# A change to a kernel

A Trainium2 kernel in raw Bass. Each change is traced through the code before it is run; then its result is given, and at the end why.

## The inputs

From the reference program:

~~~python
D_MODEL = 2048
BATCH = 1
SEQ = 256
DEPTH = 1
DEC_BATCH = 8
DEC_SEQ = 1
PAST_LEN = 1024
PAGE_SIZE = 128
N_HEADS = 8
HEAD_DIM = 64
V_DIM = 2 * HEAD_DIM
ATTN_QK = N_HEADS * 2 * HEAD_DIM
ATTN_WIDTH = N_HEADS * V_DIM
D_CONV = 1024
CONV_WIDTH = 3
D_FF = 5632
ROPE_THETA = 500000.0
ROT_DIM = HEAD_DIM // 4
Q_BLOCK = 128
LN_EPS = 1e-5
NEG_INF = -1e30
DEEPNORM_ALPHA = (2.0 * DEPTH) ** 0.25
DEEPNORM_BETA = (8.0 * DEPTH) ** -0.25
SPLIT_SIZES = (ATTN_QK, ATTN_QK, ATTN_WIDTH, D_CONV, D_CONV, D_CONV, D_MODEL, D_MODEL)
SPLIT_OFFSETS = [int(o) for o in np.cumsum(SPLIT_SIZES)[:-1]]
D_IN = int(sum(SPLIT_SIZES))
kernel_name = 'hybrid_diffattn_shortconv_macaron_deepnorm_step'
_drawn_inputs = setup_inputs
def setup_inputs(seed: int = 0) -> dict:
    key = jax.random.key(seed)
    ks = jax.random.split(key, 24)
    n_pages = PAST_LEN // PAGE_SIZE
    n_used = DEC_BATCH * n_pages
    n_pool = n_used + (n_used + 3) // 4
    def nrm(k, shape, scale):
        return jax.random.normal(k, shape, jnp.float32) * scale
    return {
        'x_prompt': nrm(ks[0], (BATCH, SEQ, D_MODEL), 1.0),
        'x_sample': nrm(ks[1], (DEC_BATCH, DEC_SEQ, D_MODEL), 1.0),
        'cache_k': nrm(ks[2], (DEPTH, n_pool, PAGE_SIZE, N_HEADS, V_DIM), 1.0),
        'cache_v': nrm(ks[3], (DEPTH, n_pool, PAGE_SIZE, N_HEADS, V_DIM), 1.0),
        'state_conv': nrm(ks[4], (DEPTH, DEC_BATCH, CONV_WIDTH - 1, D_CONV), 1.0),
        'page_table': jax.random.permutation(ks[5], n_pool)[:n_used].reshape(DEC_BATCH, n_pages).astype(jnp.int32),
        'ln_g': 1.0 + nrm(ks[6], (DEPTH, 3, D_MODEL), 0.02),
        'ln_b': nrm(ks[7], (DEPTH, 3, D_MODEL), 0.02),
        'ffn1_w_gate': nrm(ks[8], (DEPTH, D_MODEL, D_FF), D_MODEL ** -0.5),
        'ffn1_w_up': nrm(ks[9], (DEPTH, D_MODEL, D_FF), D_MODEL ** -0.5),
        'ffn1_w_down': nrm(ks[10], (DEPTH, D_FF, D_MODEL), D_FF ** -0.5 * DEEPNORM_BETA),
        'w_in': nrm(ks[11], (DEPTH, D_MODEL, D_IN), D_MODEL ** -0.5),
        'conv_w': nrm(ks[12], (DEPTH, CONV_WIDTH, D_CONV), CONV_WIDTH ** -0.5),
        'lambda_q1': nrm(ks[13], (DEPTH, HEAD_DIM), 0.1),
        'lambda_k1': nrm(ks[14], (DEPTH, HEAD_DIM), 0.1),
        'lambda_q2': nrm(ks[15], (DEPTH, HEAD_DIM), 0.1),
        'lambda_k2': nrm(ks[16], (DEPTH, HEAD_DIM), 0.1),
        'subln_g': 1.0 + nrm(ks[17], (DEPTH, V_DIM), 0.02),
        'w_attn_out': nrm(ks[18], (DEPTH, ATTN_WIDTH, D_MODEL), ATTN_WIDTH ** -0.5 * DEEPNORM_BETA),
        'w_conv_out': nrm(ks[19], (DEPTH, D_CONV, D_MODEL), D_CONV ** -0.5 * DEEPNORM_BETA),
        'w_o': nrm(ks[20], (DEPTH, D_MODEL, D_MODEL), D_MODEL ** -0.5 * DEEPNORM_BETA),
        'ffn2_w_gate': nrm(ks[21], (DEPTH, D_MODEL, D_FF), D_MODEL ** -0.5),
        'ffn2_w_up': nrm(ks[22], (DEPTH, D_MODEL, D_FF), D_MODEL ** -0.5),
        'ffn2_w_down': nrm(ks[23], (DEPTH, D_FF, D_MODEL), D_FF ** -0.5 * DEEPNORM_BETA),
    }
def setup_inputs(seed=0):
    import zlib
    import numpy as np
    out = dict(_drawn_inputs(seed))
    spreads = {}
    factors = {'lambda_q1': 7.841, 'lambda_k1': 8.0, 'lambda_q2': 7.725, 'lambda_k2': 8.0, 'subln_g': 8.0}
    for name, (base, spread) in spreads.items():
        noise = np.random.default_rng([zlib.crc32(name.encode()), seed]).standard_normal(out[name].shape)
        drawn = base * np.exp(spread * noise) if base else spread * noise
        out[name] = __import__('jax').numpy.asarray(drawn.astype(out[name].dtype))
    for name, factor in factors.items():
        out[name] = (out[name] * factor).astype(out[name].dtype)
    return out
~~~

## The kernel

This version passes the check below. Parts that the changes do not touch are left out, as marked.

~~~python
import itertools
from contextlib import ExitStack, contextmanager
import numpy as np
import concourse.bass as bass
from concourse import mybir
ALU = mybir.AluOpType
ACT = mybir.ActivationFunctionType
F32 = mybir.dt.float32
F32R = mybir.dt.float32r
I32 = mybir.dt.int32
AX = mybir.AxisListType.X
P = 128
D = 2048
T = 256
B = 8
N = T + B
F = 5632
HEADS, HD, VD = 8, 64, 128
DC = 1024
PAGE, PAGES = 128, 8
DT, FT, AT = D // P, F // P, DC // P
KC, MC = 2, 4
RING = 4
LEAD = 3
WARM = 10
WC = MC * P
ALPHA = 2.0 ** 0.25
# ... lines 28 to 38 stand in the diff
NEG = -1e30
ROT = 8
SLOTS = PAGES + 1
PT = 2
PAGE_SLOTS = 9
SEQS = 4
GROUPS = B // SEQS
HEAD_STATS = 22
LATE = DT - MC
# ... lines 48 to 54 left out
    def add(self, by=1):
# ... lines 56 to 82 left out
def program(nc, a, out):
    with ExitStack() as ctx:
        def sem(name):
            return ctx.enter_context(nc.semaphore(name))
# ... lines 87 to 120 left out
        ident = at("ident", [P, P])
        ones = at("ones", [P, P])
# ... lines 123 to 134 left out
        shift = at("shift", [P, N])
        mean_at = top
        mean = at("mean", [P, N])
        mean_sq = at("mean_sq", [P, N])
        rstd = at("rstd", [P, N])
# ... lines 140 to 190 left out
        sig_conv = at("sig_conv", [P, DT, N])
        q_bcast = at("q_bcast", [P, SEQS, DC], F32, g_at + DT * TILE - SEQS * DC * 4)
# ... lines 193 to 204 left out
        sig_attn = shifted("sig_attn", [P, DT, N], F32, c_at)
# ... lines 206 to 227 left out
        ps = ctx.enter_context(nc.psum_tensor("ps", [P, 8, 512], F32))
# ... lines 229 to 254 left out
        ln_first_sum = sem("ln_first_sum")
        ln_shifted = sem("ln_shifted")
        ln_squared = sem("ln_squared")
        ln_partial = sem("ln_partial")
        ln_sums = sem("ln_sums")
        ln_mean = sem("ln_mean")
        ln_mean_sq = sem("ln_mean_sq")
# ... lines 262 to 267 stand in the diff
        ln_out = sem("ln_out")
        y_from_act = sem("y_from_act")
        y_from_dve = sem("y_from_dve")
        y_from_pool = sem("y_from_pool")
        ln_mean_copied = sem("ln_mean_copied")
        raw_hi_ready = sem("raw_hi_ready")
        raw_ready = sem("raw_ready")
# ... lines 275 to 366 left out
        SOFTMAX = [K_MULT[PAGES_K // 2 - 1] + 2, K_MULT[-1] + 2]
# ... lines 368 to 392 left out
        def _(sp):
            n = Count()
            def chunk(w, k0, col):
                sp.wait_ge(w_lo_ready, n.add())
                s = (n.n - 1) % RING
                src = w[k0 * P:(k0 + KC) * P, bass.ds(col, WC)].rearrange("(k p) n -> p k n", p=P)
                sp.dma_start(w_raw[:, s], src).then_inc(w_landed[s], 16)
            def x_pair(i):
                two = slice(KC * i, KC * (i + 1))
                sp.dma_start(y_norm[:, two], a["x_t"][:, two]).then_inc(x_in[i], 16)
            def first_chunks(gate, up):
                n.add(2)
                for k in range(KC):
                    for s, w in enumerate((gate, up)):
                        sp.dma_start(w_raw[:, s, k], w[k * P:(k + 1) * P, 0:WC]
                                     ).then_inc(w_landed_first[s] if k == 0 else w_landed[s], 16)
            def ffn(gate, up, down, before=None):
# ... lines 410 to 419 left out
                with loop(sp, FFN_PAIRS - 1, (n, 2 * K_CH)) as i:
# ... lines 421 to 424 left out
            def out_pair(w, chunks, i, part=slice(None)):
                for p, c in [(p, c) for p in range(2) for c in range(chunks)][part]:
                    chunk(w, KC * c, i * (2 * WC) + p * WC)
            def out_proj(w, chunks):
                with loop(sp, OUT_PAIRS, (n, 2 * chunks)) as i:
                    out_pair(w, chunks, i)
            def page_numbers(order, first, count):
                return nc.values_load_multi_w_load_instructions(
                    page_ids[0:1, order, first:first + count], engines=[mybir.EngineType.SP],
                    min_val=0, max_val=a["cache_k"].shape[1] - 1)[1]
            def page(cache, number, i):
                slot = i % PAGE_SLOTS
                sp.dma_start(kv_ring[:, slot], cache[0, bass.ds(number, 1)].rearrange("a k h e -> (a k) (h e)")
                             ).then_inc(kv_landed[slot], 16)
            numbers = {}
            def pages(x):
                for i, (_, kind, n_) in enumerate(PAGE_ORDER):
                    if PAGE_LOAD[i] != x:
                        continue
                    if i == 0:
                        sp.wait_ge(page_ids_in, 32)
                        sp.wait_ge(ln_mean, 1)
# ... lines 447 to 449 left out
                    if i >= PAGE_SLOTS:
                        _, was, m = PAGE_ORDER[i - PAGE_SLOTS]
                        if was == "k":
                            sp.wait_ge(k_free, m + 1)
                        else:
                            sp.wait_ge(v_free, m // SEQS + 1)
# ... lines 456 to 464 left out
                    chunk(a[w][0], KC * c, col)
                    pages(x)
                    x += 1
            out_proj(a["w_attn_out"][0], A_CH)
            out_proj(a["w_o"][0], K_CH)
            ffn(a["ffn2_w_gate"][0], a["ffn2_w_up"][0], a["ffn2_w_down"][0])
            y_out = out["y_t"].rearrange("(t p) n -> p t n", p=P)
# ... lines 472 to 483 stand in the diff
            sp.wait_ge(conv_stored, 16 * 2)
        @block.gpsimd
        def _(pool):
            nc.gpsimd.memset(ones[:], 1.0).then_inc(made, 1)
            nc.gpsimd.memset(ident[:], 0.0).then_inc(made, 1)
            nc.gpsimd.memset(mask[:], 0.0).then_inc(made, 1)
            nc.gpsimd.memset(eps[:, 0:1], LN_EPS / ALPHA ** 2).then_inc(made, 1)
# ... lines 491 to 493 left out
            nc.gpsimd.affine_select(out=ident[:], in_=ident[:], compare_op=ALU.not_equal, fill=1.0, base=0,
# ... lines 495 to 513 left out
            def query(b):
                pool.dma_start(q_bcast[:, b % SEQS], q_scratch[b:b + 1].broadcast_to([P, DC])
                               ).then_inc(qb_landed[b % SEQS], 16)
            def gather_rotated(z):
                for half, c in itertools.product(range(2), range(2)):
                    first = c * HD + half * ROT
                    pool.dma_start(rot[c * HD:(c + 1) * HD, half], z[first:first + ROT, :, 0:T]).then_inc(rot_in, 16)
            def put_back(k, z):
                pool.wait_ge(roped, k)
                for half, c in itertools.product(range(2), range(2)):
                    first = c * HD + half * ROT
                    pool.dma_start(z[first:first + ROT, :, 0:T], rot[c * HD:(c + 1) * HD, half]).then_inc(rot_back, 16)
# ... lines 526 to 533 left out
            gather_rotated(z_k)
            for b in range(SEQS, B):
                pool.wait_ge(k_mult, PAGES * (b - SEQS + 1))
                query(b)
                if b == SEQS:
                    put_back(2, z_k)
            pool.wait_ge(ln_mean_copied, 1)
# ... lines 541 to 549 stand in the diff
        def _(pe):
            n = Count()
            uses = [Count(), Count()]
            def products(banks, s, m, k, hi, lo, kt, last):
                acc = ps[:, 4 * banks + m, 0:N]
                wh, wl = w_hi[:, s, k, m * P:(m + 1) * P], w_lo[:, s, k, m * P:(m + 1) * P]
                nc.tensor.matmul(acc, wh, hi[:, kt], start=(kt == 0), stop=False)
# ... lines 557 to 564 left out
            def panel_chunk(banks, hi, lo, c, chunks, ready=None, first_bank=None, last_bank=None, by_tile=True):
                pe.wait_ge(w_lo_ready, n.add() + RING)
                s = (n.n - 1) % RING
                if c == 0 and ready is not None:
                    for k in range(KC):
                        pe.wait_ge(*ready(k))
                        for m in range(MC):
                            if k == 0:
                                bank_free(banks, m, first_bank, last_bank)
                            mm = products(banks, s, m, k, hi, lo, k, False)
                    mm.then_inc(w_used, 1)
# ... lines 576 to 578 left out
                if c < chunks - 1 or not by_tile:
                    for k, m in itertools.product(range(KC), range(MC)):
# ... lines 581 to 583 left out
                        mm = products(banks, s, m, k, hi, lo, c * KC + k, last)
                        if last and m < MC - 1:
                            mm.then_inc(tile_done, 1)
                    mm.then_inc(w_used, 1)
                    return
                for m in range(MC):
                    for k in range(KC):
                        kt = c * KC + k
                        mm = products(banks, s, m, k, hi, lo, kt, kt == chunks * KC - 1)
                    mm.then_inc(w_used if m == MC - 1 else tile_done, 1)
# ... lines 594 to 600 left out
            def side_by_side(hi, lo, chunks, ready):
                for k in range(KC):
                    for s in range(2):
# ... lines 604 to 608 left out
                        for m in range(MC):
                            if k == 0:
                                bank_free(s, m, None, None)
                            mm = products(s, s, m, k, hi, lo, k, False)
                        if k == KC - 1:
                            mm.then_inc(w_used, 1)
# ... lines 615 to 617 left out
            def panel_by_tile(banks, hi, lo, chunks):
# ... lines 619 to 624 left out
                for m in range(MC):
                    for c, s in zip((chunks - 2, chunks - 1), slots):
                        for k in range(KC):
                            kt = c * KC + k
                            mm = products(banks, s, m, k, hi, lo, kt, kt == chunks * KC - 1)
                        if m == MC - 1:
                            mm.then_inc(w_used, 1)
                        elif c == chunks - 1:
                            mm.then_inc(tile_done, 1)
# ... lines 634 to 642 left out
            def first_panels(k):
                for banks, c in itertools.product(range(2), range(K_CH)):
# ... lines 645 to 649 left out
                    for m in range(MC):
# ... lines 651 to 653 left out
                        for kk in range(KC):
# ... lines 655 to 659 left out
                            mm = nc.tensor.matmul(acc, wl, hi, start=False, stop=(kt == DT - 1))
                        if m == MC - 1:
                            mm.then_inc(w_used, 1)
                        elif c == K_CH - 1:
                            mm.then_inc(tile_done, 1)
# ... lines 665 to 682 left out
            def all_features(bank, x, start, stop):
                return nc.tensor.matmul(ps[:, bank, 0:N], ones[:], x, start=start, stop=stop)
            def by_block(bank, x, start, stop):
                for j in range(BLOCKS):
                    mm = nc.tensor.matmul(ps[QUARTER * j:QUARTER * (j + 1), bank, 0:BLOCK], ones[:, 0:QUARTER],
                                          x[:, BLOCK * j:BLOCK * (j + 1)], start=start, stop=stop, skip_group_check=True)
                return mm
            def out_and_norm(k, hi, lo, chunks, ready=None):
# ... lines 691 to 697 left out
                if k < NORMS:
# ... lines 699 to 703 left out
                by_block(1, one_sum[:], True, False)
                pe.wait_ge(ln_squared, 7 * k - 1)
                by_block(2, y_norm[:, DT - 2], True, False)
                pe.wait_ge(out_of[1], uses[1](MC))
                by_block(1, y[:, DT - 1], False, True).then_inc(ln_sums, 1)
                pe.wait_ge(ln_partial, 2 * k)
                by_block(2, sq_sum[:], False, False)
# ... lines 711 to 721 stand in the diff
                                             z[:, t, j * P:(j + 1) * P], ident[:])
                mm.then_inc(turned, 1)
            def to_rows():
                nc.tensor.transpose(ps[0:ROWS, 4, 0:P], s_cols[:], ident[:]).then_inc(turned, 1)
            pe.sem_inc(w_used, RING)
            for banks in range(2):
                pe.sem_inc(out_of[banks], MC)
            pe.wait_ge(made, 1)
            for _ in range(WARM):
                nc.tensor.matmul(ps[:, 2 * MC - 1, 0:P], ones[:], ones[:], start=True, stop=True)
            ffn(1, 0, 1)
            first_panels(1)
            def prompt_scores(h):
# ... lines 735 to 742 left out
                for c in range(2):
                    q, k = z_q[c * HD:(c + 1) * HD, h], z_k[c * HD:(c + 1) * HD, h]
                    nc.tensor.matmul(ps[:, 4 + c, 0:P], q[:, 0:P], k[:, 0:P], start=True, stop=True)
                    mm = nc.tensor.matmul(ps[:, 4 + c, P:3 * P], q[:, P:T], k[:, 0:T], start=True, stop=True)
                mm.then_inc(sc_done, 1)
            def turn_attention(h):
                pe.wait_ge(at_ready, h + 1)
                for b in range(3):
                    mm = nc.tensor.transpose(ps[:, 4, b * P:(b + 1) * P], attn[:, b], ident[:])
                mm.then_inc(at_turned, 1)
# ... lines 753 to 758 left out
            def turn_out(i):
                pe.wait_ge(o_normed, i + 1)
                for k in range(len(NORMED[i]) * PT):
                    mm = nc.tensor.transpose(ps[:, 4 + k // 4, (k % 4) * P:(k % 4 + 1) * P],
                                             o_tok[:, k // PT, k % PT], ident[:])
                mm.then_inc(o_kept, 1)
            def page_values(step):
# ... lines 766 to 771 left out
                for half in range(2):
                    for k in range(SEQS):
                        at_page = PAD * (1 - g) + (k * SLOTS + j) * 2 * HEADS
                        rows = slice(k * P // SEQS, (k + 1) * P // SEQS)
                        mm = nc.tensor.matmul(ps[rows, 6 + half], s_flat[:, at_page:at_page + P // SEQS].bitcast(F32),
                                              kv_ring[:, slots[k], half * WC:(half + 1) * WC],
                                              start=(j == 0), stop=(j == PAGES - 1), skip_group_check=True)
                mm.then_inc(v_free, 1)
            def middle(x):
# ... lines 781 to 785 left out
                if x == LAMBDA_SUM:
                    pe.wait_ge(lam_prod_ready, 2)
                    nc.tensor.matmul(ps[:, 7, 0:2], ones[0:HD, :], lam_prod[:], start=True, stop=True).then_inc(lam_sum, 1)
# ... lines 789 to 806 left out
                for g in range(GROUPS):
                    turn, sums = SOFTMAX_BANKS[g]
                    if x == SOFTMAX[g] - 1:
# ... lines 810 to 812 left out
                        nc.tensor.transpose(ps[0:64, turn, 0:P], s_max[:], ident[:]).then_inc(ss_turned, 1)
                    if x == SOFTMAX[g] + 1:
                        pe.wait_ge(ss_diag, g + 1)
                        nc.tensor.matmul(ps[:, turn, 0:64], ones[0:64], s_diag[:], start=True, stop=True).then_inc(ss_bcast, 1)
                    if x == SOFTMAX[g] + 7:
                        pe.wait_ge(ss_sums, g + 1)
                        nc.tensor.matmul(ps[:, sums, 0:64], ones[:], s_max[:], start=True, stop=True).then_inc(ss_den, 1)
# ... lines 820 to 832 left out
                if x == BY_HEAD:
                    pe.wait_ge(sums_ready, 1)
                    for h in range(HEADS):
                        at_col = (h % MC) * (P - 1)
                        mm = nc.tensor.transpose(ps[:, 6 + h // MC, at_col:at_col + P], s_sums[:, h * VD:(h + 1) * VD], ident[:])
                    mm.then_inc(by_head, 1)
                if x == BY_HEAD + 3:
                    pe.wait_ge(os_square, 1)
                    nc.tensor.matmul(ps[:, 7, 0:B * HEADS], ones[:], o_sqs[:], start=True, stop=True).then_inc(os_sumsq, 1)
# ... lines 842 to 854 left out
        def _(sc):
# ... lines 856 to 859 left out
            def split_hi(times):
                for _ in range(times):
# ... lines 862 to 865 left out
                    nc.scalar.activation(w_hi[:, s], w_raw[:, s], ACT.Copy).then_inc(w_hi_ready, 1)
# ... lines 867 to 889 left out
            def hi_pair(k, i):
                if k == 0:
                    two = slice(KC * i, KC * (i + 1))
                    sc.wait_ge(x_in[i], 16)
                    nc.scalar.activation(x_hi[:, two], y_norm[:, two], ACT.Copy).then_inc(x_hi_ready, 1)
                    return
                for t in range(KC * i, KC * (i + 1)):
                    sc.wait_ge(ln_scaled, (k - 1) * DT + t + 1)
# ... lines 898 to 906 left out
            def raw_tiles(k, tiles):
                for t in tiles:
                    nc.scalar.activation(raw[:, raw_slot(t, 0), 0:N], y[:, t], ACT.Copy,
                                         scale=ln_g[:, k - 1, t:t + 1]).then_inc(raw_hi_ready, 1)
# ... lines 911 to 922 left out
            def h_high(i, done):
                sc.wait_ge(*done)
                nc.scalar.activation(h_hi[:, bass.ds(i * MC, MC)], hid[:], ACT.Copy).then_inc(h_hi_ready, 1)
# ... lines 926 to 949 left out
            def out_and_norm(k, chunks):
                split_hi(chunks + 4)
                sc.wait_ge(ln_shifted, 3 * k - 2)
                square(slice(0, MC))
                nc.scalar.activation(warm[:], eps[:, 1:2], ACT.Sqrt)
                if k < NORMS:
                    nc.scalar.activation(early_columns(0), early_gb(k), ACT.Copy).then_inc(raw_hi_ready, 1)
# ... lines 957 to 959 left out
                square(slice(MC, 2 * MC))
                if k < NORMS:
# ... lines 962 to 964 left out
                square(slice(2 * MC, 3 * MC))
                if k < NORMS:
                    raw_tiles(k, range(2 * MC, 3 * MC))
                split_hi(chunks - 1 if k < NORMS else chunks - 1 - LEAD)
# ... lines 969 to 971 left out
                for m in range(MC):
                    sc.wait_ge(out_of[1], out_n[1](m + 1 - MC))
                    square(slice(DT - MC + m, DT - MC + m + 1))
                if k < NORMS:
                    split_hi(1)
                    nc.scalar.activation(late_columns(0), late_gb(k), ACT.Copy).then_inc(raw_hi_ready, 1)
                    raw_tiles(k, range(LATE, DT))
                    split_hi(1)
                    sc.wait_ge(ln_mean, k)
                    nc.scalar.activation(mean_sq[:], mean[:], ACT.Square).then_inc(ln_mean_sq, 1)
                    split_hi(1)
                    sc.wait_ge(ln_var, k)
                    nc.scalar.activation(rstd[:], sq_sum[:], ACT.Sqrt, bias=eps[:, 0:1]).then_inc(ln_std, 1)
# ... lines 985 to 994 left out
                            split_hi(1)
                    split_hi(1)
                    return
                sc.wait_ge(ln_sums, 2 * k - 1)
                by_row = slice(0, BLOCKS * QUARTER)
                nc.scalar.activation(mean_sq[by_row, 0:BLOCK], ps[by_row, 1, 0:BLOCK], ACT.Square, scale=1.0 / D).then_inc(ln_mean_sq, 1)
# ... lines 1001 to 1014 stand in the diff
                sc.wait_ge(turned, k)
                nc.scalar.activation(dst, ps[:, bank:bank + 2].rearrange("p b n -> p (b n)"), ACT.Copy).then_inc(tok_ready, 1)
            def sample_rows(dst):
                k = tokens.n = tokens.n + 1
                sc.wait_ge(turned, k)
                nc.scalar.activation(dst, ps[0:ROWS, 4, 0:P], ACT.Copy).then_inc(tok_ready, 1)
# ... lines 1021 to 1038 left out
            def attention_turned(h):
                sc.wait_ge(at_turned, h + 1)
                nc.scalar.activation(attn_t[:], ps[:, 4, 0:3 * P].rearrange("p (b q) -> p b q", b=3),
                                     ACT.Copy).then_inc(att_ready, 1)
            def prompt_out(h):
                i = next(i for i, heads in enumerate(NORMED) if h in heads)
# ... lines 1045 to 1047 left out
                for part in range(2):
                    o = ps[:, 5, part * VD:(part + 1) * VD]
                    first = stats[:, h, 12 + 2 * part:13 + 2 * part]
                    nc.scalar.activation(o_tok[:, h - NORMED[i][0], part], o, ACT.Copy, scale=first)
                    nc.scalar.activation(o, o, ACT.Square, scale=first,
                                         accum_out=stats[:, h, 18 + part:19 + part]).then_inc(o_ready, 1)
            def out_of_panel(name, i):
                if name == "k":
                    take_out(0, K_CH, ACT.Copy, lambda m: z_k[:, MC * i + m])
                if name == "v":
                    take_out(0, K_CH, ACT.Copy, lambda m: z_v[:, MC * i + m])
                if name == "c":
# ... lines 1060 to 1064 left out
                    take_out(0, K_CH, ACT.Copy, lambda m: z_all[:, MC * i + m])
# ... lines 1066 to 1072 left out
            def sample_columns(z):
                nc.scalar.activation(s_cols[:].rearrange("p (b t) -> p t b", t=AT), z[:, :, T:N], ACT.Copy).then_inc(cols_ready, 1)
# ... lines 1075 to 1077 left out
            for x in range(LEAD, MIDDLE + LEAD):
# ... lines 1079 to 1086 left out
                if x - LEAD + 1 in ends:
                    out_of_panel(*PANELS[ends.index(x - LEAD + 1)][:2])
# ... lines 1089 to 1108 left out
                if x == V_TURN + LEAD + 1:
                    tokens(v_tok[:, 0], 4)
                    tokens(v_tok[:, 1], 6)
                    nc.scalar.activation(v_new[:], z_v[:, :, T:N], ACT.Copy).then_inc(v_new_ready, 1)
# ... lines 1113 to 1121 left out
                for i, heads in enumerate(NORMED):
                    if x == NORM[i]:
                        sc.wait_ge(o_ready, 2 * (heads[-1] + 1))
                        nc.scalar.activation(stats[:, heads[0]:heads[-1] + 1, 20:22], stats[:, heads[0]:heads[-1] + 1, 18:20],
                                             ACT.Sqrt, bias=eps[:, 1:2], scale=1.0 / VD).then_inc(o_std, 1)
                    if x == NORM[i] + LEAD + 2:
                        sc.wait_ge(o_kept, i + 1)
                        nc.scalar.activation(
                            o_all[:, heads[0]:heads[-1] + 1, 0:T],
                            ps[:, 4:6].rearrange("p b n -> p (b n)")[:, 0:len(heads) * T].rearrange("p (h n) -> p h n", n=T),
                            ACT.Copy, scale=subln[:]).then_inc(o_turned, 1)
                for g in range(GROUPS):
                    if x == SOFTMAX[g] + 7:
                        sc.wait_ge(ss_shift, g + 1)
                        nc.scalar.activation(scores[:, SEQS * g:SEQS * (g + 1)], scores[:, SEQS * g:SEQS * (g + 1)],
                                             ACT.Exp, scale=SCALE).then_inc(ss_exp, 1)
                    if x == SOFTMAX[g] + 12:
# ... lines 1139 to 1142 left out
                        nc.scalar.activation(s_split[:, :, :, 0], s_attn(g), ACT.Copy).then_inc(ss_hi, 1)
# ... lines 1144 to 1147 left out
                for half in range(2):
                    if x == CONV + 20 + half:
                        sc.wait_ge(conv_done, half + 1)
                        four = slice(MC * half, MC * (half + 1))
                        nc.scalar.activation(yc_hi[:, four], conv_o[:, four], ACT.Copy).then_inc(conv_hi, 1)
                if x == SUMS_OUT[0] + LEAD + 1:
# ... lines 1154 to 1157 left out
                    nc.scalar.activation(s_sums[:], ps[:, 6:8].rearrange("p c n -> p (c n)"), ACT.Copy,
                                         scale=group_rows[:, 0:1]).then_inc(sums_kept, 1)
# ... lines 1160 to 1162 left out
                if x == BY_HEAD + 7:
                    sc.wait_ge(os_sumsq, 1)
                    nc.scalar.activation(o_sqs[:], ps[:, 7, 0:B * HEADS], ACT.Sqrt,
                                         bias=eps[:, 1:2], scale=1.0 / VD).then_inc(os_std, 1)
                t = (x - (MIDDLE + LEAD - A_CH)) * KC
                if t >= 0:
# ... lines 1169 to 1173 left out
                    nc.scalar.activation(o_hi[:, t:t + KC], o_all[:, t:t + KC], ACT.Copy).then_inc(o_hi_ready, 1)
            panels_m = Count()
            with loop(sc, OUT_PAIRS, *at_.steps(A_CH), (panels_m, 2)) as i:
                for banks in range(2):
# ... lines 1178 to 1181 left out
                    nc.scalar.activation(m_hi[:, four], sig_conv[:, four], ACT.Copy).then_inc(m_hi_ready, 1)
# ... lines 1183 to 1186 left out
        def _(v):
# ... lines 1188 to 1192 left out
            def then(ins):
                ins.then_inc(dve_step, 1)
                v.wait_ge(dve_step, own.add())
            def split_lo(times, page=None):
                for _ in range(times):
# ... lines 1198 to 1202 left out
                    V.tensor_tensor(w_lo[:, s], w_raw[:, s], w_hi[:, s].bitcast(F32), ALU.subtract).then_inc(w_lo_ready, 1)
# ... lines 1204 to 1224 left out
            def over_tiles(x, tiles):
                return x.rearrange("p (a n) -> p a n", a=1).broadcast_to([P, tiles, N])
# ... lines 1227 to 1232 left out
            def centre(i):
                two = y[:, KC * i:KC * (i + 1)]
                then(V.tensor_tensor(two, two, over_tiles(mean[:], KC), ALU.subtract))
            def scale_x(k, i):
                for t in range(KC * i, KC * (i + 1)):
                    V.scalar_tensor_tensor(y_norm[:, t], y[:, t], ln_g[:, k - 1, t:t + 1], rstd[:],
                                           ALU.mult, ALU.mult).then_inc(ln_scaled, 1)
            def first_chunks():
                for k in range(KC):
                    for s in range(2):
# ... lines 1243 to 1247 left out
                        V.tensor_tensor(w_lo[:, s, k], w_raw[:, s, k], w_hi[:, s, k].bitcast(F32),
                                        ALU.subtract).then_inc(first_lo if k < KC - 1 else w_lo_ready, 1)
                        if s == 0:
                            v.wait_ge(x_hi_first if k == 0 else x_hi_ready, 1)
                            V.tensor_tensor(x_lo[:, k], y_norm[:, k], x_hi[:, k].bitcast(F32),
                                            ALU.subtract).then_inc(x_ready, 1)
            def lo_pair(k, i):
                if k == 0:
                    two = slice(KC * i, KC * (i + 1))
                    v.wait_ge(x_hi_ready, i + 1)
                    V.tensor_tensor(x_lo[:, two], y_norm[:, two], x_hi[:, two].bitcast(F32),
                                    ALU.subtract).then_inc(x_ready, KC)
                    return
                for t in range(KC * i, KC * (i + 1)):
                    v.wait_ge(ln_out, (k - 1) * DT + t + 1)
                    V.scalar_tensor_tensor(x_lo[:, t], y_norm[:, t], ln_b[:, k - 1, t:t + 1], x_hi[:, t].bitcast(F32),
                                           ALU.add, ALU.subtract).then_inc(x_ready, 1)
# ... lines 1265 to 1280 left out
            def raw_tiles(k, tiles):
                for t in tiles:
                    v.wait_ge(raw_hi_ready, RAW_STEPS * (k - 1) + t + (2 if t < LATE else 3))
                    V.scalar_tensor_tensor(raw[:, raw_slot(t, 1), 0:N], y[:, t], ln_g[:, k - 1, t:t + 1],
                                           raw[:, raw_slot(t, 0), 0:N].bitcast(F32), ALU.mult, ALU.subtract).then_inc(raw_ready, 1)
            def norm_and_apply(k, chunks, factor):
# ... lines 1287 to 1294 left out
                V.tensor_scalar(mean[:], ps[:, MC, 0:N], 1.0 / D, None, ALU.mult).then_inc(ln_mean, 1)
                v.wait_ge(raw_hi_ready, RAW_STEPS * (k - 1) + LATE + 2)
                V.tensor_tensor(late_columns(1), late_gb(k), late_columns(0).bitcast(F32), ALU.subtract).then_inc(raw_ready, 1)
                raw_tiles(k, range(LATE, LATE + KC))
                v.wait_ge(ln_mean_sq, k)
                V.scalar_tensor_tensor(sq_sum[:], ps[:, MC + 1, 0:N], 1.0 / D, mean_sq[:], ALU.mult,
                                       ALU.subtract).then_inc(ln_var, 1)
# ... lines 1302 to 1321 left out
            def first_panel_out(banks, dst):
# ... lines 1323 to 1328 left out
                V.tensor_tensor(dst, acc[:, :, 0:N], over_tiles(rstd[:], MC), ALU.mult).then_inc(out_of[banks], MC)
# ... lines 1330 to 1334 left out
            def out_and_norm(k, chunks, factor):
# ... lines 1336 to 1341 left out
                sum_four(one_sum, y, 0, first=True).then_inc(ln_first, 1)
                split_lo(3)
                v.wait_ge(ln_first_sum, k)
                then(V.tensor_scalar(shift[:], ps[:, 0, 0:N], 1.0 / (MC * P), None, ALU.mult))
                V.tensor_tensor(y[:, 0:MC], y[:, 0:MC], over_tiles(shift[:], MC), ALU.subtract).then_inc(ln_shifted, 1)
                split_lo(1)
                V.scalar_tensor_tensor(one_sum[:], shift[:], -float(MC), one_sum[:], ALU.mult, ALU.add)
# ... lines 1349 to 1351 left out
                then(sum_four(sq_sum, y_norm, 0, first=True))
                split_lo(1)
                if k < NORMS:
                    v.wait_ge(raw_hi_ready, RAW_STEPS * (k - 1) + 1)
                    V.tensor_tensor(early_columns(1), early_gb(k), early_columns(0).bitcast(F32), ALU.subtract).then_inc(raw_ready, 1)
                    raw_tiles(k, range(MC))
                split_lo(chunks - 7)
                for p in range(1, 3):
# ... lines 1360 to 1370 left out
                    if k < NORMS:
                        raw_tiles(k, range(MC * p, MC * (p + 1)))
                    split_lo(chunks - 5 - (LEAD - 1 if p == 2 and k == NORMS else 0))
                if k < NORMS:
# ... lines 1375 to 1377 left out
                def add_squares(m, signal=None):
                    v.wait_ge(ln_squared, 7 * k - 3 + m)
                    ins = V.tensor_tensor(sq_sum[:], sq_sum[:], y_norm[:, DT - MC + m], ALU.add)
# ... lines 1381 to 1384 left out
                def add_sums(m):
# ... lines 1386 to 1389 left out
                    ins = V.tensor_tensor(one_sum[:], one_sum[:], y[:, DT - MC + m], ALU.add)
                    if m < MC - 2:
                        then(ins)
                    else:
                        ins.then_inc(ln_partial, 1)
                    if m == 1:
                        add_squares(0)
                residual_panel(1, chunks, 3 * MC, factor, after=add_sums)
                v.wait_ge(ln_sums, 2 * k)
                v.wait_ge(ln_mean_sq, k)
# ... lines 1400 to 1422 stand in the diff
                    V.tensor_scalar(y_norm[:, t], y_norm[:, t], ln_g[:, k - 1, t:t + 1], ln_b[:, k - 1, t:t + 1],
                                    ALU.mult, ALU.add).then_inc(y_from_dve, 1)
            def ffn_pair(i, chunks):
                at_.skip_panel(0, chunks)
                up_out(i, 2 * K_CH - chunks, lambda m: (out_of[0], out_n[0](m + 1 - MC)))
            def up_out(i, chunks, gate):
                for m in range(MC):
# ... lines 1430 to 1435 left out
            def h_low(i):
                v.wait_ge(h_hi_ready, panels_h.add())
                V.tensor_tensor(h_lo[:, bass.ds(i * MC, MC)], hid[:],
                                h_hi[:, bass.ds(i * MC, MC)].bitcast(F32), ALU.subtract).then_inc(h_ready, 1)
# ... lines 1440 to 1487 left out
            def rope_sample(rows):
                x = rows.rearrange("p (g d) -> p g d", d=HD)
                x1, x2 = x[:, :, 0:ROT], x[:, :, ROT:2 * ROT]
                cos, sin = (rope_cs[:, f].rearrange("p (a r) -> p a r", a=1).broadcast_to([ROWS, 2, ROT]) for f in range(2))
# ... lines 1492 to 1538 left out
            def head_norm(i):
                heads = slice(NORMED[i][0], NORMED[i][-1] + 1)
                v.wait_ge(o_std, i + 1)
                rstd = stats[:, heads, 20:22]
# ... lines 1543 to 1563 left out
            def softmax(x, g):
                first = SOFTMAX[g]
# ... lines 1566 to 1573 left out
                if x == first + 3:
                    v.wait_ge(ss_turned, g + 1)
                    then(V.tensor_reduce(s_col[:], ps[0:64, turn, 0:P], AX, ALU.max))
                    V.tensor_scalar(s_diag[:], ident[0:64, 0:64], s_col[:], None, ALU.mult).then_inc(ss_diag, 1)
                if x == first + 5:
                    v.wait_ge(ss_bcast, g + 1)
                    top_score = ps[:, turn, 0:64].rearrange("p (b a c) -> p b a c", b=SEQS, a=1)
                    V.tensor_tensor(mine, mine, top_score.broadcast_to([P, SEQS, SLOTS, 16]), ALU.subtract).then_inc(ss_shift, 1)
# ... lines 1582 to 1595 left out
                if x == first + 13:
                    v.wait_ge(ss_hi, g + 1)
                    V.tensor_tensor(s_split[:, :, :, 1], s_attn(g), s_split[:, :, :, 0].bitcast(F32),
                                    ALU.subtract).then_inc(ss_split, 1)
# ... lines 1600 to 1605 left out
            def conv(x):
                taps = [conv_state[:, :, :, 0], conv_state[:, :, :, 1], u[:, :, T:N]]
                for half in range(2):
# ... lines 1609 to 1626 left out
                    if x == CONV + 22 + half:
                        v.wait_ge(conv_hi, half + 1)
                        v.wait_ge(conv_stored, 16 * 2)
                        V.tensor_tensor(yc_lo[:, four], conv_o[:, four], yc_hi[:, four].bitcast(F32),
                                        ALU.subtract).then_inc(yc_ready, 1)
# ... lines 1632 to 1652 left out
            for x in range(LEAD, MIDDLE + LEAD):
# ... lines 1654 to 1726 left out
                if t >= 0:
                    v.wait_ge(o_hi_ready, t // KC + 1)
                    V.tensor_tensor(o_lo[:, t:t + KC], o_all[:, t:t + KC], o_hi[:, t:t + KC].bitcast(F32),
                                    ALU.subtract).then_inc(o_split, 1)
            panels_m = Count()
            with loop(v, OUT_PAIRS, *at_.steps(A_CH), (panels_m, 2)) as i:
                for banks in range(2):
# ... lines 1734 to 1744 left out
                    V.tensor_tensor(m_lo[:, four], sig_conv[:, four], m_hi[:, four].bitcast(F32), ALU.subtract).then_inc(m_ready, 1)
# ... lines 1746 to 1750 left out
    both = np.stack([np.cos(ang), np.sin(ang)]).astype(np.float32)
# ... lines 1752 to 1791 left out
~~~

## The check

Each version is built for the chip and then run in the instruction-level simulator with its race detector on. The run must end, and the outputs must be finite and agree with the reference within bounds. A version can fail by a data race, a semaphore race, a deadlock, NaN or inf, wrong values, a read of memory that it has not written, or a refusal by the build. The simulator fills memory that was never written with NaN and refuses most reads of bytes that still belong to an earlier tile.

## Change 1, to the kernel above

~~~diff
--- before.py
+++ after.py
@@ -28,11 +28,13 @@
 LN_EPS = 1e-5
 NORMS = 3
 PAIRS = DT // KC
-POOL_CENTRES = (1, 3, 4, 5, 6)
+POOL_CENTRES = (1, 3, 5, 7)
+PE_CENTRES = (2, 4, 6)
+CENTRE_BANKS = (0, 4), (6, 7)
 BLOCKS, BLOCK, QUARTER = 3, 88, 32
-ACT_SHIFTS = (0, 1, 2, 3, 4, 5, 6, 7, 8, 9, 12, 14)
-POOL_SHIFTS = (10, 11)
-DVE_SHIFTS = (13, 15)
+ACT_SHIFTS = (0, 1, 2, 3, 4, 5, 6, 7, 10, 11, 12)
+POOL_SHIFTS = (8, 9, 13)
+DVE_SHIFTS = (14, 15)
 ROWS = B * AT
 LAMBDA_INIT = 0.8 - 0.6
 SCALE = HD ** -0.5
@@ -262,6 +264,8 @@
         ln_inverse = sem("ln_inverse")
         ln_spread = sem("ln_spread")
         ln_centred = sem("ln_centred")
+        pe_centred = sem("pe_centred")
+        ln_spread_copied = sem("ln_spread_copied")
         ln_var = sem("ln_var")
         ln_std = sem("ln_std")
         ln_scaled = sem("ln_scaled")
@@ -472,12 +476,11 @@
             for i in range(PAIRS - 2):
                 two = slice(KC * i, KC * (i + 1))
                 if KC * i in POOL_SHIFTS:
-                    sp.wait_ge(y_from_pool, KC)
+                    sp.wait_ge(y_from_pool, POOL_SHIFTS.index(KC * i) + KC)
                 else:
-                    sp.wait_ge(y_from_act, KC * (i + 1))
+                    sp.wait_ge(y_from_act, ACT_SHIFTS.index(KC * i) + KC)
                 sp.dma_start(y_out[:, two], y_norm[:, two]).then_inc(y_stored, 16)
-            sp.wait_ge(y_from_act, len(ACT_SHIFTS))
-            sp.wait_ge(y_from_dve, 2)
+            sp.wait_ge(y_from_dve, len(DVE_SHIFTS))
             sp.dma_start(y_out[:, DT - KC:DT], y_norm[:, DT - KC:DT]).then_inc(y_stored, 16)
             sp.wait_ge(y_stored, 16 * PAIRS)
             sp.wait_ge(kv_stored, 16 * 2)
@@ -541,9 +544,9 @@
             for i in POOL_CENTRES:
                 two = y[:, KC * i:KC * (i + 1)]
                 nc.gpsimd.tensor_tensor(two, two, mean[:].rearrange("p (a n) -> p a n", a=1).broadcast_to([P, KC, N]),
-                                        ALU.subtract).then_inc(ln_centred, 1)
-            pool.wait_ge(ln_scaled, (NORMS - 1) * DT + POOL_SHIFTS[-1] + 1)
+                                        ALU.add).then_inc(ln_centred, 1)
             for t in POOL_SHIFTS:
+                pool.wait_ge(ln_scaled, (NORMS - 1) * DT + KC * (t // KC + 1))
                 nc.gpsimd.tensor_scalar(y_norm[:, t], y_norm[:, t], ln_g[:, NORMS - 1, t:t + 1], ln_b[:, NORMS - 1, t:t + 1],
                                         ALU.mult, ALU.add).then_inc(y_from_pool, 1)
         @block.tensor
@@ -711,11 +714,30 @@
                 pe.wait_ge(ln_squared, 7 * k)
                 by_block(2, y_norm[:, DT - 1], False, True).then_inc(ln_sums, 1)
                 all_features(0, y[:, DT - 1], False, True).then_inc(ln_mean, 1)
+                def keep(i, a):
+                    nc.tensor.matmul(ps[:, CENTRE_BANKS[i % 2][a], 0:N], ident[:], y[:, KC * PE_CENTRES[i] + a],
+                                     start=True, stop=False)
+                def less_mean(i):
+                    for a in range(KC):
+                        mm = nc.tensor.matmul(ps[:, CENTRE_BANKS[i % 2][a], 0:N], ident[:], mean[:], start=False, stop=True)
+                    mm.then_inc(pe_centred, 1)
+                keep(0, 1)
                 pe.wait_ge(ln_inverse, 1)
-                for j in range(BLOCKS):
-                    row = slice(QUARTER * j, QUARTER * j + 1)
-                    mm = nc.tensor.matmul(ps[:, 1 + j, 0:BLOCK], ones[row], rstd[row, 0:BLOCK], start=True, stop=True)
-                mm.then_inc(ln_spread, 1)
+                for first in (1, 1 + MC):
+                    for j in range(BLOCKS):
+                        row = slice(QUARTER * j, QUARTER * j + 1)
+                        mm = nc.tensor.matmul(ps[:, first + j, 0:BLOCK], ones[row], rstd[row, 0:BLOCK], start=True, stop=True)
+                    mm.then_inc(ln_spread, 1)
+                pe.wait_ge(ln_mean_copied, 1)
+                keep(0, 0)
+                less_mean(0)
+                pe.wait_ge(ln_spread_copied, 1)
+                for i in range(1, len(PE_CENTRES)):
+                    if i >= 2:
+                        pe.wait_ge(ln_scaled, (NORMS - 1) * DT + KC * (PE_CENTRES[i - 2] + 1))
+                    for a in range(KC):
+                        keep(i, a)
+                    less_mean(i)
             def to_tokens(z, j, bank):
                 for t in range(AT):
                     mm = nc.tensor.transpose(ps[:, bank + t // 4, (t % 4) * P:(t % 4 + 1) * P],
@@ -1001,14 +1023,17 @@
                 sc.wait_ge(ln_var, k)
                 nc.scalar.activation(rstd[by_row, 0:BLOCK], sq_sum[by_row, 0:BLOCK], ACT.Sqrt, bias=eps[by_row, 0:1]).then_inc(ln_std, 1)
                 sc.wait_ge(ln_mean, k)
-                nc.scalar.activation(mean[:], ps[:, 0, 0:N], ACT.Copy, scale=1.0 / D).then_inc(ln_mean_copied, 1)
+                nc.scalar.activation(mean[:], ps[:, 0, 0:N], ACT.Copy, scale=-1.0 / D).then_inc(ln_mean_copied, 1)
+                sc.wait_ge(ln_spread, 2)
+                nc.scalar.activation(shift[:].rearrange("p (j n) -> p j n", n=BLOCK), ps[:, 1 + MC:2 * MC, 0:BLOCK], ACT.Copy
+                                     ).then_inc(ln_spread_copied, 1)
                 for t in ACT_SHIFTS:
                     sc.wait_ge(ln_scaled, (k - 1) * DT + KC * (t // KC + 1))
                     nc.scalar.activation(y_norm[:, t], y_norm[:, t], ACT.Identity, bias=ln_b[:, k - 1, t:t + 1],
                                          scale=ln_g[:, k - 1, t:t + 1]).then_inc(y_from_act, 1)
                 two = slice(DT - 2 * KC, DT - KC)
                 sc.wait_ge(y_from_act, len(ACT_SHIFTS))
-                sc.wait_ge(y_from_dve, 1)
+                sc.wait_ge(y_from_pool, len(POOL_SHIFTS))
                 sc.dma_start(out["y_t"].rearrange("(t p) n -> p t n", p=P)[:, two], y_norm[:, two]).then_inc(y_stored, 16)
             def tokens(dst, bank):
                 k = tokens.n = tokens.n + 1
@@ -1400,23 +1425,26 @@
                 by_row = slice(0, BLOCKS * QUARTER)
                 V.scalar_tensor_tensor(sq_sum[by_row, 0:BLOCK], ps[by_row, 2, 0:BLOCK], 1.0 / D, mean_sq[by_row, 0:BLOCK],
                                        ALU.mult, ALU.subtract).then_inc(ln_var, 1)
-                def centre_last(i):
-                    two = y[:, KC * i:KC * (i + 1)]
-                    then(V.scalar_tensor_tensor(two, over_tiles(ps[:, 0, 0:N], KC), -1.0 / D, two, ALU.mult, ALU.add))
                 v.wait_ge(ln_std, k)
                 V.reciprocal(rstd[by_row, 0:BLOCK], rstd[by_row, 0:BLOCK]).then_inc(ln_inverse, 1)
                 v.wait_ge(ln_mean_copied, 1)
-                centre_last(0)
+                then(V.tensor_tensor(y[:, 0:KC], y[:, 0:KC], over_tiles(mean[:], KC), ALU.add))
                 v.wait_ge(ln_spread, 1)
                 for i in range(PAIRS):
                     two = slice(KC * i, KC * (i + 1))
+                    centred, inverse = y[:, two], ps[:, 1:1 + BLOCKS, 0:BLOCK]
                     if i in POOL_CENTRES:
                         v.wait_ge(ln_centred, POOL_CENTRES.index(i) + 1)
-                    elif i > 0:
-                        centre_last(i)
+                    elif i in PE_CENTRES:
+                        j = PE_CENTRES.index(i)
+                        v.wait_ge(pe_centred, j + 1)
+                        first, second = CENTRE_BANKS[j % 2]
+                        v.wait_ge(ln_spread_copied, 1)
+                        centred = ps[:, first:second + 1:second - first, 0:N]
+                        inverse = shift[:].rearrange("p (j n) -> p j n", n=BLOCK)
                     V.tensor_tensor(y_norm[:, two].rearrange("p a (j n) -> p a j n", n=BLOCK),
-                                    y[:, two].rearrange("p a (j n) -> p a j n", n=BLOCK),
-                                    ps[:, 1:1 + BLOCKS, 0:BLOCK].rearrange("p (a j) n -> p a j n", a=1).broadcast_to([P, KC, BLOCKS, BLOCK]),
+                                    centred.rearrange("p a (j n) -> p a j n", n=BLOCK),
+                                    inverse.rearrange("p (a j) n -> p a j n", a=1).broadcast_to([P, KC, BLOCKS, BLOCK]),
                                     ALU.mult).then_inc(ln_scaled, KC)
                 v.wait_ge(ln_scaled, k * DT)
                 for t in DVE_SHIFTS:
~~~

### Trace

1. The hunks, in order.
- Constants: `POOL_CENTRES` becomes (1, 3, 5, 7), new `PE_CENTRES` (2, 4, 6) and `CENTRE_BANKS` (0, 4), (6, 7). The shift tuples are redistributed.
- Semaphores: new `pe_centred` and `ln_spread_copied`.
- SP: per-pair output waits use tuple indices. The last pair waits only for `y_from_dve`.
- Pool: centres add `mean`. Each shift waits on `ln_scaled`.
- PE: `keep` and `less_mean` write banks 0, 4, 6, 7. The spread goes to banks 1-3 and 5-7.
- ACT: `mean` is negated, `shift` receives banks 5-7, and the stored pair waits on Pool.
- DVE: the pair-0 centre reads `mean`, and the scale reads PSUM for PE pairs.

2. Coverage. DT is 16, PAIRS 8. ACT has 0..7, 10, 11, 12; Pool has 8, 9, 13; DVE has 14, 15. Together these are 16 tiles, each once. Centres: pair 0 on DVE, 1, 3, 5, 7 on Pool, 2, 4, 6 on PE. That is all eight pairs, each once.

3. SP waits. Loop i = 0..5. Pair 0: `ACT_SHIFTS.index(0)+2` = 2. Pair 3: index(6)+2 = 8. Pair 4: tile 8 is in Pool, index 0+2 = 2, tiles 8 and 9. Pair 5: index(10) = 8, wait 10, tiles 10 and 11. Pair 6 is stored by ACT, after 11 ACT increments and 3 Pool increments, so tiles 12 and 13 are finished. Pair 7 waits for `y_from_dve` 2, tiles 14 and 15. The store total is 6 + 1 + 1 = 8, equal to PAIRS. The `y_from_act`, `y_from_pool` and `y_from_dve` counts each come from one engine in order.

4. Pool. Its adds follow `pool.wait_ge(ln_mean_copied, 1)`. Could Pool touch a pair while PE reads it? Pool pairs are 1, 3, 5, 7; PE reads tiles 4, 5, 8, 9, 12, 13. They are disjoint. Pair 7 holds tile 15, which earlier PE matmuls read, but the last of these incremented `ln_mean`, which ACT awaited before the mean copy. Shifts wait at t=8, 9 for 2*16+10 = 42, and at t=13 for 32+14 = 46. Scale increments are 2 per pair in order, so 42 is met after pair 4 and 46 after pair 6. That matches the tiles.

5. PE, `keep(0, 1)`: `CENTRE_BANKS[0][1]` is bank 4, with tile y[:, 5]. It is placed before the `ln_inverse` wait. Who used bank 4? MC is 4, so bank 4 is m=0 of the last residual panel, tile 12. DVE drained it in `residual_panel(1, ...)`. `pe.wait_ge(out_of[1], uses[1](MC))` stands before the tile-15 sums, so all four banks of panel 1 have been drained. Banks 5, 6 and 7 are free by the same wait. Does the norm use bank 4? For k = NORMS the printed sums are banks 0, 1, 2. ACT's Square reads bank 1. Bank 4 is clear.

6. Spread. `first` takes 1 then 5: banks 1, 2, 3 and 5, 6, 7. Bank 1 holds the mean sums read by ACT's Square, and bank 2 the squares read by DVE for `ln_var`. `ln_inverse` follows both: DVE waits `ln_mean_sq`, then computes, then waits `ln_std`, then the reciprocal. Its completion follows `sq_sum`'s read, since ACT waited on `ln_var`. Bank 3 is the panel-0 bank, as before; its drain was ordered by the old path too, and `ln_inverse` from DVE comes later than every DVE drain. `ones[row]` gives [1, 128] with rstd row [1, 88]: K of 1, start partitions 0, 32, 64. Output is [128, 88]. `ln_spread` reaches 1 after banks 1-3 and 2 after banks 5-7.

7. `keep(0, 0)` writes bank 0 with start=True after `ln_mean_copied`. Bank 0 held the total. ACT's read has finished by that semaphore. Does DVE still read bank 0? `centre_last`, which read the total there, is removed, and pair 0 now uses `mean[:]`. The earlier `shift` read of bank 0 is followed by many ordered steps. Clear.

8. `less_mean(0)`: bank 0 first, `ident * mean` with start=False onto tile 4, then bank 4 onto tile 5. Did anything between `keep(0,1)` and here clear bank 4's bits? The spread matmuls touched banks 1-3 and 5-7 only. By the Trainium skill's PSUM page, a start clears just its own 2 KiB bank. The sum is y - mean in fp32. `mean` was written by ACT as -1/D times the sum, so adding it is right. `mean` and `y` are plain F32 names and `ident` is F32, as the transposes use it; the `ones` and `y` sums pair the same types. The array multiplies F32 by a 0/1 matrix, which preserves values to fp32 product accuracy.
 Identity readiness: the printed `pe.wait_ge(made, 1)` covers ones; ident was consumed by many transposes long before, with a wait that stands in left-out lines.

9. Second trips. `pe.wait_ge(ln_spread_copied, 1)` precedes i=1, which writes banks 6 and 7 for tiles 8, 9. ACT's copy of banks 5-7 has then completed. At i=2, `PE_CENTRES[0]`=2, wait 32 + 2*3 = 38, which is the scale of pairs 0, 1, 2. Then banks 0, 4 are reused for tiles 12, 13. DVE's read of banks 0, 4 occurred in pair 2. Clear. No circle: pair 3 needs Pool, and pair 4 needs pe_centred 2, which has no `ln_scaled` wait.

10. Bank conflicts, read against write. DVE reads banks 1-3 during pairs 0, 1, 3, 5, 7 while PE writes 5-7, then 0, 4, 6, 7. They are disjoint. DVE PE pairs: j=0 reads 0 and 4 via `ps[:, 0:5:4]`; 6 and 7 via `ps[:, 6:8:1]`; j=2 reads 0 and 4 again. While DVE reads 0, 4 in pair 2, PE writes 6, 7. ACT reads 5-7 only after `ln_spread` 2 and PE writes bank 0 and bank 4 then. DVE begins pair 0 at `ln_spread` 1 on banks 1-3 and ACT is on 5-7. Disjoint too.

11. Does DVE's scale for a PE pair take two PSUM inputs? `centred` is PSUM; `inverse` is `shift`, in SBUF. The PSUM page warns that only one tensor input may be PSUM, and this holds in both branches: for other pairs `centred` is y. The view of `shift` is [128, 3, 88], 264 = N. Good.

12. `shift` overwrite. Former readers of `shift`: DVE subtractions and the running-sum update, all before DVE's `ln_inverse`. ACT waits `ln_spread` 2, which follows `ln_inverse`. Could ACT or Pool read it? The omitted lines may, but the reads feed the statistics.
 Address overlap: `mean_at = top` follows `shift`, and `mean`, `mean_sq`, `rstd` are sequential. Whether a name aliases `shift` sits in left-out lines, but its own use under k=3 shows the bytes are live there already. ACT's PSUM output AP is [128, 3, 88] to match.

13. `mean` negated: who else reads it at k=3? DVE `centre(i)` subtracts `mean`, but serves only the norms with k < NORMS. Pool and DVE both add. Does `mean` being written race with prior reads? It is as before. `then(...)` for pair 0 precedes its scale by a wait.

14. Scale output: does y_norm overwrite anything in use? PE read y_norm[:, 15] for bank 2 before `ln_sums`. Pool, ACT and DVE shifts each wait for the scale. y tiles of PE pairs are read-only now. The in-place Pool y writes occur before `ln_centred` 1..4, index order 1, 3, 5, 7.

15. Semaphore wait shapes. `ln_spread`'s wait on DVE is `>= 1`, while PE may already add the second increment. Both increments come from PE in order, and the value only rises. `y_from_pool` has readers SP at 2 and ACT at 3, single writer. `ln_mean_copied` waits are by PE, Pool and DVE at 1. The PE wait order gives no cycle: ln_mean is incremented before `ln_inverse` is awaited, and ACT's `ln_std` precedes its wait for `ln_mean`.

16. The tile-5 read in `keep(0, 1)`: who last wrote y[:, 5]? DVE's residual panels and shift subtraction, covered by the sums PE itself took. No other engine writes tile 5 afterwards, since the old `centre_last` is gone. Tiles 8, 9, 12, 13 are likewise final by `ln_mean`.
 The start without stop in bank 4 while other groups open in banks 1-3, 5-7 keeps one group per bank.

17. Forecast. No printed line leaves a fault. The riskiest new access is PE reusing banks 6 and 7 after the rstd spread, closed by `pe.wait_ge(ln_spread_copied, 1)`. The residue is precision of the identity path and unseen aliases. A pass is expected.

Verdict before the run: it passes the check (chance of passing: 82 in 100).

### Result

The version passed the check. It also gave the right result on a Trainium2 chip.

## Why change 1 passed

A near version failed with a data race:

~~~text
PsumBankConflict: PSUM bank conflict (core 0): DVE READ(ps) and the earlier Activation READ(ps) both use PSUM bank 1, partitions 0-31, and nothing orders them: the earlier instruction is Activation instruction #1165 and engine DVE is only synchronized with Activation instructions through #1164.
Prior Instruction I-18685 : ACT Activation wait:S[ln_spread]>=1 out=[dt.float32@shift_71_set:[[264, 128], [1, 264]]] in=[dt.float32@ps_set+512:[[4096, 128], [512, 3], [1, 88]], 0, 1, 0] func=ActivationFunctionType.Copy  update:S[ln_spread_copied]++1
[cut]
~~~

From that version to this one (the hunks that bear on the fault; 3 others are left out):

~~~diff
--- before.py
+++ after.py
@@ -714,26 +715,27 @@
                 by_block(2, y_norm[:, DT - 1], False, True).then_inc(ln_sums, 1)
                 all_features(0, y[:, DT - 1], False, True).then_inc(ln_mean, 1)
-                def banks_of(i):
-                    first = MC + KC * (i % 2)
-                    return range(first, first + KC)
-                def keep(i):
-                    for a, bank in enumerate(banks_of(i)):
-                        nc.tensor.matmul(ps[:, bank, 0:N], ident[:], y[:, KC * PE_CENTRES[i] + a], start=True, stop=False)
+                def keep(i, a):
+                    nc.tensor.matmul(ps[:, CENTRE_BANKS[i % 2][a], 0:N], ident[:], y[:, KC * PE_CENTRES[i] + a],
+                                     start=True, stop=False)
                 def less_mean(i):
-                    for bank in banks_of(i):
-                        mm = nc.tensor.matmul(ps[:, bank, 0:N], ident[:], mean[:], start=False, stop=True)
+                    for a in range(KC):
+                        mm = nc.tensor.matmul(ps[:, CENTRE_BANKS[i % 2][a], 0:N], ident[:], mean[:], start=False, stop=True)
                     mm.then_inc(pe_centred, 1)
-                keep(0)
+                keep(0, 1)
                 pe.wait_ge(ln_inverse, 1)
-                for j in range(BLOCKS):
-                    row = slice(QUARTER * j, QUARTER * j + 1)
-                    mm = nc.tensor.matmul(ps[:, 1 + j, 0:BLOCK], ones[row], rstd[row, 0:BLOCK], start=True, stop=True)
-                mm.then_inc(ln_spread, 1)
+                for first in (1, 1 + MC):
+                    for j in range(BLOCKS):
+                        row = slice(QUARTER * j, QUARTER * j + 1)
+                        mm = nc.tensor.matmul(ps[:, first + j, 0:BLOCK], ones[row], rstd[row, 0:BLOCK], start=True, stop=True)
+                    mm.then_inc(ln_spread, 1)
                 pe.wait_ge(ln_mean_copied, 1)
+                keep(0, 0)
                 less_mean(0)
+                pe.wait_ge(ln_spread_copied, 1)
                 for i in range(1, len(PE_CENTRES)):
                     if i >= 2:
                         pe.wait_ge(ln_scaled, (NORMS - 1) * DT + KC * (PE_CENTRES[i - 2] + 1))
-                    keep(i)
+                    for a in range(KC):
+                        keep(i, a)
                     less_mean(i)
             def to_tokens(z, j, bank):
@@ -1023,6 +1025,6 @@
                 sc.wait_ge(ln_mean, k)
                 nc.scalar.activation(mean[:], ps[:, 0, 0:N], ACT.Copy, scale=-1.0 / D).then_inc(ln_mean_copied, 1)
-                sc.wait_ge(ln_spread, 1)
-                nc.scalar.activation(shift[:].rearrange("p (j n) -> p j n", n=BLOCK), ps[:, 1:1 + BLOCKS, 0:BLOCK], ACT.Copy
+                sc.wait_ge(ln_spread, 2)
+                nc.scalar.activation(shift[:].rearrange("p (j n) -> p j n", n=BLOCK), ps[:, 1 + MC:2 * MC, 0:BLOCK], ACT.Copy
                                      ).then_inc(ln_spread_copied, 1)
                 for t in ACT_SHIFTS:
~~~

After `ln_spread` reaches 1, DVE scales pair 0 with `ps[:, 1:1 + BLOCKS, 0:BLOCK]`, banks 1 to 3. For the PE pairs DVE reads the same spread values from `shift`, where ACT copies them, and DVE first waits for `ln_spread_copied` at pair 2, the first PE pair.

The near version had ACT copy `ps[:, 1:1 + BLOCKS, 0:BLOCK]` after `sc.wait_ge(ln_spread, 1)`. The message names that copy, ACT instruction #1165, and a DVE read of bank 1, ordered only through #1164. The DVE instruction is not printed; it is likely the pair 0 scale.

Here PE repeats the spread, `for first in (1, 1 + MC)`, and ACT waits for 2 and reads `ps[:, 1 + MC:2 * MC, 0:BLOCK]`, banks 5 to 7. DVE stays on banks 1 to 3. PE meanwhile writes only banks 0 and 4, and `pe.wait_ge(ln_spread_copied, 1)` holds its writes to banks 6 and 7 until the copy ends.

The deciding rule is in the message and in the Trainium skill's PSUM page: two engines on one bank and quadrant must be ordered, two reads included. The page measured ACT-read with DVE-read as a collision. The near version on a chip: not run. This version also gave the right result on the chip.

The trace in hindsight. The forecast was right. Step 10 decided it: DVE on banks 1 to 3, ACT on banks 5 to 7, PE on banks 0 and 4 during the copy. Step 9 supplied the guard on banks 6 and 7. Step 17 ranked that PE reuse as the riskiest access, while the near run failed on the ACT and DVE reads that step 10 separates.

One sentence is false: the end of step 12 speaks of ACT's PSUM output AP of [128, 3, 88], but in that copy PSUM is the input, `ps[:, 1 + MC:2 * MC, 0:BLOCK]`, and the output is `shift` in SBUF. The shapes do match, so the slip does not touch the forecast.

Identity readiness in step 8 and the possible aliasing of `shift` in step 12 rested on left-out lines. The passing check and the chip result show no fault from either, nor from the precision doubt in step 17.

To carry over. When a change adds an engine that reads a PSUM bank another engine is already reading, look for an order between the two reads or for separate banks, because reads against reads also conflict.
